# A change to a kernel

A Trainium2 kernel in Tile. Each change is traced through the code before it is run; then its result is given, and at the end why.

## The inputs

From the reference program:

~~~python
D_MODEL = 1024
BATCH = 1
SEQ = 256
DEPTH = 2
HEAD_DIM = 64
BLOCK = 128
A_GROUPS = ((128, 1), (512, 4), (2048, 16))
A_HEADS = 12
A_W = A_HEADS * HEAD_DIM
B_Q_HEADS = 16
B_KV_HEADS = 2
B_WINDOW = 128
B_QW = B_Q_HEADS * HEAD_DIM
B_KVW = B_KV_HEADS * HEAD_DIM
C_HEADS = 8
C_KEY_DIM = 64
C_VAL_DIM = 128
C_CHUNK = 128
C_QK = C_HEADS * C_KEY_DIM
C_V = C_HEADS * C_VAL_DIM
N_BRANCH = 3
D_FF = 2816
ROPE_THETA = 10000.0
LN_EPS = 1e-5
ALPHA = (2.0 * DEPTH) ** 0.25
BETA = (8.0 * DEPTH) ** -0.25
IN_SPLITS = (A_W, A_W, A_W, A_W, A_W, A_W, A_W, A_W, A_W, B_QW, B_KVW, B_KVW, C_QK, C_QK, C_V, C_V, N_BRANCH * D_MODEL)
V_COLS = (2, 5, 8, 11, 14)
IN_COLS = sum(IN_SPLITS)
kernel_name = 'hybrid_dilated_swa_retention_macaron_deepnorm'
_drawn_inputs = setup_inputs
def setup_inputs(seed: int = 0) -> dict:
    key = jax.random.key(seed)
    ks = jax.random.split(key, 20)
    f32 = jnp.float32
    def nrm(k, shape, scale):
        return jax.random.normal(k, shape, f32) * scale
    x = jax.random.normal(ks[0], (BATCH, SEQ, D_MODEL), f32)
    offsets = jax.random.randint(ks[1], (BATCH, 1), 0, 4096, dtype=jnp.int32)
    positions = (jnp.arange(SEQ, dtype=jnp.int32)[None, :] + offsets).astype(jnp.int32)
    col_scale = jnp.concatenate([jnp.full((n,), BETA if i in V_COLS else 1.0, f32) for i, n in enumerate(IN_SPLITS)])
    w_in = nrm(ks[2], (DEPTH, D_MODEL, IN_COLS), D_MODEL ** -0.5) * col_scale
    gate_bias = nrm(ks[3], (DEPTH, N_BRANCH * D_MODEL), 0.02)
    attn_sinks = nrm(ks[4], (DEPTH, B_Q_HEADS), 0.5)
    w_proj_a = nrm(ks[5], (DEPTH, A_W, D_MODEL), BETA * A_W ** -0.5)
    w_proj_b = nrm(ks[6], (DEPTH, B_QW, D_MODEL), BETA * B_QW ** -0.5)
    w_proj_c = nrm(ks[7], (DEPTH, C_V, D_MODEL), BETA * C_V ** -0.5)
    w_out = nrm(ks[8], (DEPTH, D_MODEL, D_MODEL), BETA * D_MODEL ** -0.5)
    ffn1_up = nrm(ks[9], (DEPTH, D_MODEL, 2 * D_FF), D_MODEL ** -0.5)
    ffn1_down = nrm(ks[10], (DEPTH, D_FF, D_MODEL), BETA * D_FF ** -0.5)
    ffn2_up = nrm(ks[11], (DEPTH, D_MODEL, 2 * D_FF), D_MODEL ** -0.5)
    ffn2_down = nrm(ks[12], (DEPTH, D_FF, D_MODEL), BETA * D_FF ** -0.5)
    ln1_g = 1.0 + nrm(ks[13], (DEPTH, D_MODEL), 0.02)
    ln1_b = nrm(ks[14], (DEPTH, D_MODEL), 0.02)
    ln2_g = 1.0 + nrm(ks[15], (DEPTH, D_MODEL), 0.02)
    ln2_b = nrm(ks[16], (DEPTH, D_MODEL), 0.02)
    ln3_g = 1.0 + nrm(ks[17], (DEPTH, D_MODEL), 0.02)
    ln3_b = nrm(ks[18], (DEPTH, D_MODEL), 0.02)
    return {'x': x, 'positions': positions, 'w_in': w_in, 'gate_bias': gate_bias, 'attn_sinks': attn_sinks,
            'w_proj_a': w_proj_a, 'w_proj_b': w_proj_b, 'w_proj_c': w_proj_c, 'w_out': w_out,
            'ffn1_up': ffn1_up, 'ffn1_down': ffn1_down, 'ffn2_up': ffn2_up, 'ffn2_down': ffn2_down,
            'ln1_g': ln1_g, 'ln1_b': ln1_b, 'ln2_g': ln2_g, 'ln2_b': ln2_b, 'ln3_g': ln3_g, 'ln3_b': ln3_b}
def setup_inputs(seed=0):
    import zlib
    import numpy as np
    out = dict(_drawn_inputs(seed))
    spreads = {}
    factors = {'gate_bias': 64.0, 'attn_sinks': 25.19, 'w_proj_a': 4.295, 'w_proj_b': 4.003}
    for name, (base, spread) in spreads.items():
        noise = np.random.default_rng([zlib.crc32(name.encode()), seed]).standard_normal(out[name].shape)
        drawn = base * np.exp(spread * noise) if base else spread * noise
        out[name] = __import__('jax').numpy.asarray(drawn.astype(out[name].dtype))
    for name, factor in factors.items():
        out[name] = (out[name] * factor).astype(out[name].dtype)
    return out
~~~

## The kernel

This version passes the check below. Parts that the changes do not touch are left out, as marked.

~~~python
import math
from collections import deque
from contextlib import ExitStack
import numpy as np
import concourse.bass as bass
import concourse.tile as tile
from concourse import mybir
F32 = mybir.dt.float32
F32R = mybir.dt.float32r
I32 = mybir.dt.int32
AF = mybir.ActivationFunctionType
OP = mybir.AluOpType
PS = bass.MemoryType.PSUM
S, D, DEPTH, DFF = 256, 1024, 2, 2816
NA, HB, HC = 12, 16, 8
ALPHA = float(np.float32((2.0 * DEPTH) ** 0.25))
EPS = float(np.float32(1e-5))
NEG = -1e30
AW = 768
OFF_QB = 9 * AW
OFF_KB = OFF_QB + 1024
OFF_CQ = OFF_KB + 256
OFF_CK = OFF_CQ + 512
OFF_CV = OFF_CK + 512
OFF_CG = OFF_CV + 1024
OFF_G = OFF_CG + 1024
PI_ORDER = np.concatenate([np.arange(0, S, 2), np.arange(1, S, 2)])
def up_cols(j):
    return np.concatenate([np.arange(256 * j, 256 * j + 256), DFF + np.arange(256 * j, 256 * j + 256)])
def a_cols(part, s):
    return part * AW + 256 * s + np.arange(256)
def mixer_chunks():
    out = []
    for n in range(2):
        out.append(("bq", n, OFF_QB + 512 * n + np.arange(512)))
    out.append(("bkv", 0, np.concatenate([OFF_KB + np.arange(256), a_cols(8, 0)])))
    for s in range(3):
        for g in range(3):
            out.append(("aqk", (s, g), np.concatenate([a_cols(3 * g, s), a_cols(3 * g + 1, s)])))
        out.append(("av12", s, np.concatenate([a_cols(2, s), a_cols(5, s)])))
        if s == 1:
            out.append(("av3", 1, np.concatenate([a_cols(8, 1), a_cols(8, 2)])))
    out.append(("cq", 0, OFF_CQ + np.arange(512)))
    out.append(("ck", 0, OFF_CK + np.arange(512)))
    for n in range(2):
        out.append(("cg", n, OFF_CG + 512 * n + np.arange(512)))
    for n in range(2):
        out.append(("cv", n, OFF_CV + 512 * n + np.arange(512)))
    return out
def k_groups(kt):
    r = kt % 4
    return ([(0, r)] if r else []) + [(k, 4) for k in range(r, kt, 4)]
def plan():
    out = []
    std = lambda n: 512 * n + np.arange(512)
    def ffn(w):
        for j in range(11):
            out.append((w + "_up", "up", j, up_cols(j), 8))
        for n in range(2):
            out.append((w + "_down", "down", n, std(n), 22))
    ffn("ffn1")
    for kind, arg, cols in mixer_chunks():
        out.append(("w_in", kind, arg, cols, 8))
    for b, (w, kt) in enumerate((("w_proj_a", 6), ("w_proj_b", 8), ("w_proj_c", 8))):
        for n in range(2):
            out.append(("w_in", "gate", (b, n), OFF_G + 1024 * b + std(n), 8))
        for n in range(2):
            out.append((w, "proj", (b, n), std(n), kt))
    for n in range(2):
        out.append(("w_out", "out", n, std(n), 8))
    ffn("ffn2")
    return out
def unit_order():
    p = plan()
    units, outs = [], []
    for c, (_, kind, _, _, kt) in enumerate(p):
        if kind == "out":
            outs.append(c)
            if len(outs) == 2:
                units += [(c2, k, n) for k, n in k_groups(8) for c2 in outs]
        else:
            units += [(c, k, n) for k, n in k_groups(kt)]
    return p, units
def masks():
    pos = PI_ORDER
# ... lines 86 to 99 left out
def decay():
    f = np.float32
    h = np.arange(HC, dtype=f)
    lg = np.log1p(-np.exp2(f(-5.0) - h))
    i = np.arange(256, dtype=f)
    rel = i[None, :] - np.arange(128, dtype=f)[:, None]
    t = np.exp(lg[:, None, None] * np.maximum(rel, f(0.0)))
    t = np.where(rel >= 0, t, f(0.0)) * f(0.125)
    return np.ascontiguousarray(t.transpose(1, 0, 2)).astype(f)
class Kernel:
    PREP = 3
    STAGE = 3
    def __init__(self, ctx, tc, a):
        self.tc, self.nc, self.a = tc, tc.nc, a
        self.ctx = ctx
        pool = lambda n, **k: ctx.enter_context(tc.tile_pool(name=n, **k))
        self.per = pool("per", bufs=1)
        self.wst = pool("wst", bufs=self.STAGE)
        self.whl = pool("whl", bufs=4)
        self.sml = pool("sml", bufs=4)
        self.acc = pool("acc", bufs=4, space=PS)
        self.pt = pool("pt", bufs=2, space=PS)
        self.p1 = pool("p1", bufs=1, space=PS)
        self.tasks, self.fresh = [[], []], []
        self.waiting = deque()
        self.fast = False
        self.now = 0
    def start(self, gen):
        self.fresh.append(gen)
    def queue(self, gen):
        self.waiting.append((self.now + 2, gen))
    def tick(self, half):
        alive = []
        for g in self.tasks[half]:
            try:
                next(g)
                alive.append(g)
            except StopIteration:
                pass
        if self.waiting and self.waiting[0][0] <= self.now and (half == 1 or self.fast):
            g = self.waiting.popleft()[1]
            next(g)
            alive.append(g)
        self.tasks[half] = alive + self.fresh
        self.fresh = []
        self.now += 1
    def busy(self):
        return self.waiting or self.fresh or self.tasks[0] or self.tasks[1]
    def drain(self):
        while self.busy():
            self.tick(0)
            self.tick(1)
# ... lines 152 to 163 left out
        for c, k, n, _ in self.units:
# ... lines 165 to 169 left out
    def dma_until(self, u):
        while self.dma_next <= min(u, len(self.units) - 1):
            _, _, n, off = self.units[self.dma_next]
            t = self.wst.tile([128, 4, 512], F32, name="ws")
            w = self.a["w"]
            src = bass.AP(tensor=w.tensor, offset=w.offset + off, ap=[[n * 512, 128], [1, n * 512]])
            if self.dma_next:
                self.nc.sync.dma_start(t[:, :n].rearrange("p k n -> p (k n)"), src)
            else:
                for k in range(n):
                    src = bass.AP(tensor=w.tensor, offset=w.offset + off + 512 * k, ap=[[n * 512, 128], [1, 512]])
                    self.nc.sync.dma_start(t[:, k], src)
            self.staged[self.dma_next] = t
            self.dma_next += 1
    def hi_until(self, u):
        while self.hi_next <= min(u, len(self.units) - 1):
            v = self.hi_next
            n = self.units[v][2]
            self.dma_until(v)
            wh = self.whl.tile([128, 4, 512], F32R, name="wh")
            wl = self.whl.tile([128, 4, 512], F32R, name="wl")
            self.ready[v] = (wh, wl)
            if v:
                self.nc.scalar.activation(wh[:, :n], self.staged[v][:, :n], AF.Copy)
            self.hi_next += 1
    def lo_until(self, u):
        self.hi_until(u)
        while self.lo_next <= min(u, len(self.units) - 1):
            v = self.lo_next
            n = self.units[v][2]
            ws = self.staged.pop(v)
            wh, wl = self.ready[v]
            if v:
                self.nc.vector.tensor_tensor(wl[:, :n], ws[:, :n], wh[:, :n].bitcast(F32), op=OP.subtract)
            else:
                for k in range(n):
                    self.split(wh[:, k], wl[:, k], ws[:, k])
            self.lo_next += 1
            self.dma_until(v + self.STAGE)
    def mm_unit(self, u, t):
        nc = self.nc
        c, k0, n, _ = self.units[u]
        ch = self.chunks[c]
        self.fast = ch["kind"] in ("cq", "ck", "cg", "cv") or len(self.waiting) > 0 and self.waiting[0][1].__name__ == "b_item"
        if ch["ps"][t] is None:
            ch["ps"][t] = self.acc.tile([128, 512], F32, name="acc")
        ps = ch["ps"][t]
        wh, wl = self.ready[u]
        if ch["kind"] == "gate" and ch["arg"][1] == 0 and k0 == 0 and t == 0:
            self.drain()
            self.queue_yT(ch["arg"][0], 6 if ch["arg"][0] == 0 else 8)
        ch["left"][t] -= 1
        parts = self.lhs(ch, t)
        for c0, c1, f in parts:
            for k in range(n):
                h, l = f(k0 + k)
                first = k0 + k == 0 and c0 == 0
                last = ch["left"][t] == 0 and k == n - 1
                kw = dict(skip_group_check=len(parts) > 1)
                nc.tensor.matmul(ps[:, c0:c1], l, wh[:, k, c0:c1], start=first, stop=False, **kw)
                nc.tensor.matmul(ps[:, c0:c1], h, wl[:, k, c0:c1], start=False, stop=False, **kw)
                nc.tensor.matmul(ps[:, c0:c1], h, wh[:, k, c0:c1], start=False, stop=last, **kw)
        if ch["left"][t] == 0:
            getattr(self, "done_" + ch["kind"])(ch, t, ps)
            ch["ps"][t] = None
    def lhs(self, ch, t):
        kind = ch["kind"]
        def nat(hi, lo):
            return lambda k: (hi(k)[:, 128 * t:128 * t + 128], lo(k)[:, 128 * t:128 * t + 128])
        def perm(v):
            return v.rearrange("p (a c) -> p c a", c=2)[:, t]
# ... lines 241 to 248 left out
        else:
            f = nat(lambda k: self.xT[0][:, k, :], lambda k: self.xT[1][:, k, :])
            p = lambda k: (perm(self.xT[0][:, k, :]), perm(self.xT[1][:, k, :]))
            if kind in ("aqk", "av12", "av3"):
                f = p
            elif kind == "bkv":
                return [(0, 256, f), (256, 512, p)]
        return [(0, 512, f)]
    def setup(self):
        nc, a = self.nc, self.a
        self.x = [self.per.tile([128, 1024], F32, name=f"x{t}") for t in range(2)]
        for t in range(2):
            nc.scalar.dma_start(self.x[t], a["x"][128 * t:128 * t + 128])
        self.dma_until(self.STAGE - 1)
        self.ident = self.per.tile([128, 128], F32, name="ident")
        nc.scalar.dma_start(self.ident, a["ident"])
        self.xT = [self.per.tile([128, 8, 256], F32R, name=f"xT{i}") for i in range(2)]
        self.mask = self.per.tile([128, 1280], F32, name="mask")
        self.g = self.per.tile([128, 1024], F32, name="gain")
        self.b = self.per.tile([128, 1024], F32, name="bias")
        self.sink = self.per.tile([128, DEPTH, HB], F32, name="sink")
        self.nhalf = self.per.tile([128, 4], F32, name="nhalf")
        nc.vector.memset(self.nhalf, -0.5)
        self.cos = self.per.tile([128, 4, 32], F32, name="cos")
        self.sin = self.per.tile([128, 4, 64], F32, name="sin")
        self.st = [self.per.tile([128, 2, 6], F32, name=f"st{t}") for t in range(2)]
    def late_setup(self):
        nc, a = self.nc, self.a
        nc.scalar.dma_start(self.mask, a["mask"])
        sk = a["attn_sinks"]
        nc.scalar.dma_start(self.sink, bass.AP(tensor=sk.tensor, offset=sk.offset, ap=[[0, 128], [HB, DEPTH], [1, HB]]))
        with ExitStack() as c:
            p = c.enter_context(self.tc.tile_pool(name="trig", bufs=1))
            pos = p.tile([128, 4], I32, name="pos")
            nc.scalar.dma_start(pos, a["pos"])
            inv = p.tile([128, 32], F32, name="inv")
            iv = a["inv"]
            nc.scalar.dma_start(inv, bass.AP(tensor=iv.tensor, offset=iv.offset, ap=[[0, 128], [1, 32]]))
            pf = p.tile([128, 4], F32, name="pf")
            nc.vector.tensor_copy(pf, pos)
            ang = p.tile([128, 4, 32], F32, name="ang")
            for j in range(4):
                nc.vector.tensor_scalar(ang[:, j], inv, pf[:, j:j + 1], None, op0=OP.mult)
            n = p.tile([128, 4, 32], F32, name="n")
            nc.vector.tensor_scalar(n, ang, float(1.0 / (2.0 * math.pi)), None, op0=OP.mult)
            nc.vector.tensor_scalar(n, n, 12582912.0, None, op0=OP.add)
            nc.vector.tensor_scalar(n, n, 12582912.0, None, op0=OP.subtract)
            rest = 2.0 * math.pi
            for bits in (7, 7, 7, 24):
                e = math.floor(math.log2(rest))
                q = 2.0 ** (e - bits + 1)
                part = round(rest / q) * q if bits == 24 else math.floor(rest / q) * q
                rest -= part
                nc.vector.scalar_tensor_tensor(ang, n, -float(part), ang, op0=OP.mult, op1=OP.add)
            lim = 3.1415925
            nc.vector.tensor_scalar(ang, ang, lim, -lim, op0=OP.min, op1=OP.max)
            nc.scalar.activation(self.sin[:, :, 32:64], ang, AF.Sin)
            neg = p.tile([128, 4, 32], F32, name="neg")
            nc.vector.tensor_scalar(neg, ang, -1.0, None, op0=OP.mult)
            nc.vector.tensor_tensor(ang, ang, neg, op=OP.max)
            nc.vector.tensor_scalar(ang, ang, -1.0, math.pi / 2.0, op0=OP.mult, op1=OP.add)
            nc.scalar.activation(self.cos, ang, AF.Sin)
            nc.vector.tensor_scalar(self.sin[:, :, 0:32], self.sin[:, :, 32:64], -1.0, None, op0=OP.mult)
    def load_gain(self, which, l):
        nc = self.nc
        for t, n in ((self.g, "g"), (self.b, "b")):
            v = self.a[f"ln{which}_{n}"]
            nc.sync.dma_start(t, bass.AP(tensor=v.tensor, offset=v.offset + l * D, ap=[[0, 128], [1, D]]))
    def split(self, hi, lo, ps):
        self.nc.scalar.activation(hi, ps, AF.Copy)
        self.nc.vector.tensor_tensor(lo, ps, hi.bitcast(F32), op=OP.subtract)
    def x_transposes(self, t):
        nc = self.nc
        for j in range(2):
            ps = self.pt.tile([128, 4, 128], F32, name="T")
            for k in range(4):
                c = 512 * j + 128 * k
                nc.tensor.transpose(ps[:, k], self.x[t][:, c:c + 128], self.ident)
            sl = lambda v: v[:, 4 * j:4 * j + 4, 128 * t:128 * t + 128]
            self.split(sl(self.xT[0]), sl(self.xT[1]), ps)
    def residual(self, t, n, ps, scale):
        nc = self.nc
        xs = self.x[t][:, 512 * n:512 * n + 512]
        nc.vector.scalar_tensor_tensor(xs, xs, scale, ps, op0=OP.mult, op1=OP.add)
        nc.vector.bn_stats(self.st[t][:, n], xs)
    def norm(self, t, eps):
        nc = self.nc
        mv = self.sml.tile([128, 2], F32, name="mv")
        nc.vector.bn_aggr(mv, self.st[t])
        rs = self.sml.tile([128, 1], F32, name="rs")
# ... lines 339 to 345 left out
    def done_up(self, ch, t, ps):
        nc, j = self.nc, ch["arg"]
        sa = self.fp.tile([128, 256], F32, name="sa", bufs=2)
        nc.scalar.activation(sa, ps[:, :256], AF.Silu)
        if t == 0:
            self.h = self.fp.tile([128, 2, 256], F32, name="h", bufs=2)
        nc.vector.tensor_tensor(self.h[:, t], sa, ps[:, 256:], op=OP.mult)
        if t == 1:
            self.start(self.h_transposes(j, self.h))
    def h_transposes(self, j, h):
        nc = self.nc
        ps = self.pt.tile([128, 2, 256], F32, name="T")
        for b in range(2):
            for t in range(2):
                nc.tensor.transpose(ps[:, b, 128 * t:128 * t + 128], h[:, t, 128 * b:128 * b + 128], self.ident)
        self.split(self.hT[0][:, 2 * j:2 * j + 2], self.hT[1][:, 2 * j:2 * j + 2], ps)
        yield
    def done_down(self, ch, t, ps):
        n = ch["arg"]
        self.residual(t, n, ps, 2.0 * ALPHA)
        if n == 1:
            self.norm(t, 4.0 * EPS)
    def rope(self, dst, ps, trig, heads):
        nc = self.nc
        cos, sin = self.cos[:, trig], self.sin[:, trig]
        w = 64 * heads
        t1 = self.mp.tile([128, 512], F32, name="rt", bufs=2)
        t2 = self.mp.tile([128, 512], F32, name="rt", bufs=2)
        v = lambda x: x.rearrange("p (h d) -> p h d", d=64)
        hv = lambda x, i: v(x)[:, :, 32 * i:32 * i + 32]
        u = lambda x: x.rearrange("p (h d) -> p h d", d=32)
        nc.vector.tensor_tensor(u(t1[:, :w]), u(ps), cos[:, None, :].to_broadcast([128, 2 * heads, 32]), op=OP.mult)
        for i in range(2):
            nc.vector.tensor_tensor(hv(t2[:, :w], i), hv(ps, 1 - i),
                                    sin[:, None, 32 * i:32 * i + 32].to_broadcast([128, heads, 32]), op=OP.mult)
        nc.vector.tensor_tensor(dst, t1[:, :w], t2[:, :w], op=OP.add)
    def qk_task(self, ro, slab, t, srcs):
        nc = self.nc
        ps = self.pt.tile([128, 4, 128], F32, name="T")
        for i, c in enumerate(srcs):
            nc.tensor.transpose(ps[:, i], c, self.ident)
        nc.scalar.activation(slab[:, :len(srcs), 128 * t:128 * t + 128], ps[:, :len(srcs)], AF.Copy)
        yield
    def roped(self, ch, t, ps, trig, slab):
        ro = self.mp.tile([128, 512], F32, name="ro", bufs=2)
        self.rope(ro, ps, trig, 8)
        self.start(self.qk_task(ro, slab, t, [ro[:, 128 * b:128 * b + 128] for b in range(4)]))
    def new_slab(self):
        return self.mp.tile([128, 4, 256], F32, name="slab", bufs=6)
    def done_aqk(self, ch, t, ps):
        s, g = ch["arg"]
        if t == 0:
            self.aqk[s, g] = self.new_slab()
        self.roped(ch, t, ps, 2 + t, self.aqk[s, g])
    def va(self, s):
        if s not in self.av:
            self.av[s] = self.mp.tile([128, 3, 2, 256], F32, name="va", bufs=2)
        return self.av[s]
    def done_av12(self, ch, t, ps):
        s = ch["arg"]
        self.nc.scalar.activation(self.va(s)[:, 0:2, t], ps.rearrange("p (g c) -> p g c", g=2), AF.Copy)
        if t == 1 and s != 1:
            self.queue_a(s)
    def done_av3(self, ch, t, ps):
        for s in (1, 2):
            self.nc.scalar.activation(self.va(s)[:, 2, t], ps[:, 256 * s - 256:256 * s], AF.Copy)
        if t == 1:
            self.queue_a(1)
    def done_bkv(self, ch, t, ps):
        nc = self.nc
        nc.scalar.activation(self.va(0)[:, 2, t], ps[:, 256:], AF.Copy)
        if t == 0:
            self.kb = self.mp.tile([128, 2, 256], F32, name="kb", bufs=1)
            self.vb = self.mp.tile([128, 2, 128], F32, name="vb", bufs=1)
        nc.scalar.activation(self.vb[:, t], ps[:, 128:256], AF.Copy)
        ro = self.mp.tile([128, 512], F32, name="ro", bufs=2)
        self.rope(ro[:, :128], ps[:, :128], t, 2)
        nc.vector.tensor_copy(ro[:, 128:384].rearrange("p (g r d) -> p g r d", g=2, r=2),
                              ro[:, :128].rearrange("p (g d) -> p g d", g=2)[:, :, None, :].to_broadcast([128, 2, 2, 64]))
        self.start(self.qk_task(ro, self.kb, t, [ro[:, 128:256], ro[:, 256:384]]))
        if t == 1:
            for n in range(2):
                for h in range(8):
                    self.queue(self.b_item(n, h))
    def queue_a(self, s):
        for h in range(4):
            for t in range(2):
                self.queue(self.a_item(s, h, t))
    def at(self):
        return self.mp.tile([128, 512], F32, name="at", bufs=4)
    def transpose_p(self, P, n):
        nc = self.nc
        ps = self.pt.tile([128, 512], F32, name="T")
        for i in range(n):
            nc.tensor.transpose(ps[:, 128 * i:128 * i + 128], P[:, 128 * i:128 * i + 128], self.ident)
        T = self.at()
        nc.scalar.activation(T[:, :128 * n], ps[:, :128 * n], AF.Copy)
        return T
    def a_item(self, s, h, t):
        nc = self.nc
        if h == 0 and t == 0:
            self.a_den[s] = self.sml.tile([128, 2, 4], F32, name="aden", bufs=2)
            if s == 0:
                self.y[0] = self.mp.tile([128, 2, 1024], F32, name="y", bufs=3)
        den = self.a_den[s]
        r = slice(64 * (h % 2), 64 * (h % 2) + 64)
        b = h // 2
        tq = slice(128 * t, 128 * t + 128)
        Sp = self.p1.tile([128, 512], F32, name="S")
        for g in range(3):
            k = self.aqk[s, g]
            dst, keys = ((slice(0, 256), slice(0, 256)), (slice(256, 384), tq), (slice(384, 512), tq))[g]
            nc.tensor.matmul(Sp[:, dst], k[r, b, tq], k[r, 2 + b, keys], start=True, stop=True)
        P = self.at()
        mx = self.sml.tile([128, 1], F32, name="mx")
        nc.vector.tensor_tensor_reduce(out=P, in0=Sp, in1=self.mask[:, 512 * t:512 * t + 512], op0=OP.add, op1=OP.max,
                                       scale=1.0, scalar=-3e38, accum_out=mx)
        nc.vector.tensor_scalar(mx, mx, -0.125, None, op0=OP.mult)
        nc.scalar.activation(P, P, AF.Exp, bias=mx, scale=0.125, accum_out=den[:, t, h:h + 1])
        yield
        T = self.transpose_p(P, 4)
        yield
        if h == 0 and t == 0:
            self.a_u[s] = self.p1.tile([128, 2, 4, 64], F32, name="U")
        U = self.a_u[s]
        v = self.av[s][:, :, :, 64 * h:64 * h + 64]
        for i, (g, kt) in enumerate(((0, 0), (0, 1), (1, t), (2, t))):
            nc.tensor.matmul(U[:, t, h], T[:, 128 * i:128 * i + 128], v[:, g, kt], start=i == 0, stop=i == 3)
        if h == 3 and t == 1:
            rd = self.sml.tile([128, 2, 4], F32, name="ard", bufs=2)
            nc.vector.reciprocal(rd, den)
            for tt in range(2):
                nc.vector.tensor_tensor(self.y[0][:, tt, 256 * s:256 * s + 256].rearrange("p (h d) -> p h d", d=64),
                                        U[:, tt], rd[:, tt, :, None].to_broadcast([128, 4, 64]), op=OP.mult)
        yield
    def done_bq(self, ch, t, ps):
        n = ch["arg"]
        if t == 0:
            self.bq[n] = self.new_slab()
        self.roped(ch, t, ps, t, self.bq[n])
    def b_item(self, n, h):
        nc, l = self.nc, self.layer
        q = h // 4
        if h == 0 and n == 0:
            self.y[1] = self.mp.tile([128, 2, 1024], F32, name="y", bufs=3)
        if h % 4 == 0:
            self.b_den[n, q] = self.sml.tile([128, 2, 4], F32, name="bden", bufs=2)
            self.b_es[n, q] = self.sml.tile([128, 2, 4], F32, name="bes", bufs=2)
        den, es = self.b_den[n, q], self.b_es[n, q]
        r = slice(64 * (h % 2), 64 * (h % 2) + 64)
        Q, K = self.bq[n][r, h // 2], self.kb[r, n]
        Sp = self.p1.tile([128, 512], F32, name="S")
        nc.tensor.matmul(Sp[:, 0:128], Q[:, 0:128], K[:, 0:128], start=True, stop=True)
        nc.tensor.matmul(Sp[:, 128:384], Q[:, 128:256], K, start=True, stop=True)
        P = self.at()
        mx = self.sml.tile([128, 2], F32, name="bmx")
        cols = (slice(0, 128), slice(128, 384))
        mask = (self.mask[:, 1152:1280], self.mask[:, 1024:1280])
        for t in range(2):
            nc.vector.tensor_tensor_reduce(out=P[:, cols[t]], in0=Sp[:, cols[t]],
                                           in1=mask[t], op0=OP.add, op1=OP.max, scale=1.0, scalar=-3e38, accum_out=mx[:, t:t + 1])
        sk = self.sink[:, l, 8 * n + h:8 * n + h + 1]
        nc.vector.tensor_scalar(mx, mx, 0.125, sk, op0=OP.mult, op1=OP.max)
        nm = self.sml.tile([128, 2], F32, name="bnm")
        nc.vector.tensor_scalar(nm, mx, -1.0, None, op0=OP.mult)
        for t in range(2):
            nc.scalar.activation(P[:, cols[t]], P[:, cols[t]], AF.Exp, bias=nm[:, t:t + 1], scale=0.125,
                                 accum_out=den[:, t, h % 4:h % 4 + 1])
        nc.scalar.activation(es[:, :, h % 4], mx, AF.Exp, bias=sk, scale=-1.0)
        yield
        T = self.transpose_p(P, 3)
        yield
        if h % 4 == 0:
            self.b_u[n, q] = self.p1.tile([128, 2, 4, 64], F32, name="U")
        U = self.b_u[n, q]
        v = self.vb[:, :, 64 * n:64 * n + 64]
        nc.tensor.matmul(U[:, 0, h % 4], T[:, 0:128], v[:, 0], start=True, stop=True)
        nc.tensor.matmul(U[:, 1, h % 4], T[:, 128:256], v[:, 0], start=True, stop=False)
        nc.tensor.matmul(U[:, 1, h % 4], T[:, 256:384], v[:, 1], start=False, stop=True)
        if h % 4 == 3:
            nc.vector.tensor_tensor(den, den, es, op=OP.add)
            rd = self.sml.tile([128, 2, 4], F32, name="brd", bufs=2)
            nc.vector.reciprocal(rd, den)
            for t in range(2):
                c0 = 512 * n + 256 * q
                nc.vector.tensor_tensor(self.y[1][:, t, c0:c0 + 256].rearrange("p (h d) -> p h d", d=64),
                                        U[:, t], rd[:, t, :, None].to_broadcast([128, 4, 64]), op=OP.mult)
        yield
    def done_cq(self, ch, t, ps):
        if t == 0:
            self.cqk = [self.new_slab(), None]
        self.roped(ch, t, ps, t, self.cqk[0])
    def done_ck(self, ch, t, ps):
        if t == 0:
            self.cqk[1] = self.new_slab()
        self.roped(ch, t, ps, t, self.cqk[1])
        if t == 1:
            self.dec = []
            for i in range(2):
                d = self.new_slab()
                self.nc.gpsimd.dma_start(d, self.a["decay"][:, 4 * i:4 * i + 4])
                self.dec.append(d)
    def done_cg(self, ch, t, ps):
        n = ch["arg"]
        if n == 0 and t == 0:
            self.y[2] = self.mp.tile([128, 2, 1024], F32, name="y", bufs=3)
        self.nc.scalar.activation(self.y[2][:, t, 512 * n:512 * n + 512], ps, AF.Silu)
    def done_cv(self, ch, t, ps):
        n = ch["arg"]
        if t == 0:
            self.cv[n] = self.mp.tile([128, 2, 512], F32, name="va", bufs=2)
        self.nc.scalar.activation(self.cv[n][:, t], ps, AF.Copy)
        if t == 1:
            for h in range(4):
                self.queue(self.c_item(4 * n + h))
    def c_item(self, h):
        nc = self.nc
        r = slice(64 * (h % 2), 64 * (h % 2) + 64)
        Q, K = self.cqk[0][r, h // 2], self.cqk[1][r, h // 2]
        Sp = self.p1.tile([128, 512], F32, name="S")
        nc.tensor.matmul(Sp[:, 0:256], K[:, 0:128], Q, start=True, stop=True)
        nc.tensor.matmul(Sp[:, 256:384], K[:, 128:256], Q[:, 128:256], start=True, stop=True)
        A = self.at()
        dec = self.dec[h // 4][:, h % 4]
        nc.vector.tensor_tensor(A[:, 0:256], Sp[:, 0:256], dec, op=OP.mult)
        nc.vector.tensor_tensor(A[:, 256:384], Sp[:, 256:384], dec[:, 0:128], op=OP.mult)
        yield
        if h % 2 == 0:
            self.c_u = self.p1.tile([128, 2, 2, 128], F32, name="U")
        U = self.c_u
        v = self.cv[h // 4][:, :, 128 * (h % 4):128 * (h % 4) + 128]
        nc.tensor.matmul(U[:, 0, h % 2], A[:, 0:128], v[:, 0], start=True, stop=True)
        nc.tensor.matmul(U[:, 1, h % 2], A[:, 128:256], v[:, 0], start=True, stop=False)
        nc.tensor.matmul(U[:, 1, h % 2], A[:, 256:384], v[:, 1], start=False, stop=True)
        if h % 2 == 1:
            st = self.sml.tile([128, 4, 6], F32, name="cst", bufs=2)
            mv = self.sml.tile([128, 4, 2], F32, name="cmv", bufs=2)
            for i in range(4):
                nc.vector.bn_stats(st[:, i], U[:, i // 2, i % 2])
                nc.vector.bn_aggr(mv[:, i], st[:, i:i + 1])
            rs = self.sml.tile([128, 4], F32, name="crs", bufs=2)
            nc.vector.tensor_scalar(rs, mv[:, :, 1], EPS, None, op0=OP.add)
            nc.gpsimd.tensor_tensor(rs, rs, self.nhalf, op=OP.pow)
            z = self.y[2].rearrange("p t (h d) -> p t h d", d=128)[:, :, h - 1:h + 1]
            for i in range(4):
                nc.vector.scalar_tensor_tensor(z[:, i // 2, i % 2], U[:, i // 2, i % 2], mv[:, i, 0:1],
                                               z[:, i // 2, i % 2], op0=OP.subtract, op1=OP.mult)
            for t in range(2):
                nc.vector.tensor_tensor(z[:, t], z[:, t], rs[:, 2 * t:2 * t + 2, None].to_broadcast([128, 2, 128]),
                                        op=OP.mult)
        yield
    def queue_yT(self, br, nb):
        self.yT[br] = []
        for j in range(0, nb, 4):
            self.yT[br].append(tuple(self.mp.tile([128, 4, 256], F32R, name="slab", bufs=6) for _ in range(2)))
        for half in range(2):
            self.tasks[half].append(self.yT_task(br, range(2 * half, nb, 4)))
    def yT_task(self, br, blocks):
        nc = self.nc
        for b in blocks:
            ps = self.pt.tile([128, 2, 256], F32, name="T")
            for i in range(2):
                for t in range(2):
                    if br == 0:
                        dst = ps[:, i].rearrange("p (a c) -> p c a", c=2)[:, t]
                    else:
                        dst = ps[:, i, 128 * t:128 * t + 128]
                    nc.tensor.transpose(dst, self.y[br][:, t, 128 * (b + i):128 * (b + i) + 128], self.ident)
            hi, lo = self.yT[br][b // 4]
            self.split(hi[:, b % 4:b % 4 + 2], lo[:, b % 4:b % 4 + 2], ps)
            yield
    def done_gate(self, ch, t, ps):
        nc, (br, n), l = self.nc, ch["arg"], ch["layer"]
        if t == 0:
            gb = self.a["gate_bias"]
            self.gb = self.mp.tile([128, 512], F32, name="rt", bufs=2)
            nc.sync.dma_start(self.gb, bass.AP(tensor=gb.tensor, offset=gb.offset + l * 3 * D + br * D + 512 * n,
                                               ap=[[0, 128], [1, 512]]))
        g = self.at()
        self.gate[n, t] = g
        nc.vector.tensor_tensor(g, ps, self.gb, op=OP.add)
        nc.scalar.activation(g, g, AF.Sigmoid)
    def done_proj(self, ch, t, ps):
        nc, (br, n) = self.nc, ch["arg"]
        sl = slice(512 * n, 512 * n + 512)
        if br == 0 and n == 0 and t == 0:
            self.m = self.mp.tile([128, 2, 1024], F32, name="y", bufs=3)
        g = self.gate[n, t]
        m = self.m[:, t, sl]
        if br == 0:
            nc.vector.tensor_tensor(m, ps, g, op=OP.mult)
        else:
            nc.vector.tensor_tensor(g, ps, g, op=OP.mult)
            nc.vector.tensor_tensor(m, m, g, op=OP.add)
        if br == 2:
            if t == 0:
                self.mT.append(tuple(self.mp.tile([128, 4, 256], F32R, name="slab", bufs=6) for _ in range(2)))
            if t == 1:
                self.start(self.mT_task(n))
    def mT_task(self, n):
        nc = self.nc
        for b in range(0, 4, 2):
            ps = self.pt.tile([128, 2, 256], F32, name="T")
            for i in range(2):
                for t in range(2):
                    c = 512 * n + 128 * (b + i)
                    nc.tensor.transpose(ps[:, i, 128 * t:128 * t + 128], self.m[:, t, c:c + 128], self.ident)
            hi, lo = self.mT[n]
            self.split(hi[:, b:b + 2], lo[:, b:b + 2], ps)
        yield
    def done_out(self, ch, t, ps):
        n = ch["arg"]
        self.residual(t, n, ps, ALPHA)
        if n == 1:
            self.norm(t, EPS)
    def open_phase(self, kind, l):
        es = ExitStack()
        if kind == "ffn":
            self.fp = es.enter_context(self.tc.tile_pool(name="ffn", bufs=1, reuse_waits="tile"))
            self.hT = [self.fp.tile([128, 22, 256], F32R, name=f"hT{i}") for i in range(2)]
        else:
            self.mp = es.enter_context(self.tc.tile_pool(name="mix", bufs=1, reuse_waits="tile"))
# ... lines 668 to 672 left out
    def run(self):
        self.build_units()
        self.setup()
        W = 3
        which = {"ffn1": 1, "mix": 2, "ffn2": 3}
        phases = []
        for u, (c, _, _, _) in enumerate(self.units):
# ... lines 680 to 683 left out
        for i, ((l, name), s, e) in enumerate(phases):
            es = self.open_phase("mix" if name == "mix" else "ffn", l)
            if i == 0:
                self.x_transposes(0)
# ... lines 688 to 690 left out
            for u in (s, s + 1):
                self.mm_unit(u, 0)
            if i == 0:
                self.late_setup()
            self.hi_until(s + W)
            if i:
                self.x_transposes(1)
            self.mm_unit(s + 2, 0)
            self.lo_until(s + W)
            self.load_gain(which[name], l)
            for j in range(W):
                self.mm_unit(s + j, 1)
                self.tick(1)
# ... lines 704 to 729 left out
    def phase_name(self, c):
        g = self.chunks[c]["gemm"]
        return g[:4] if g.startswith("ffn") else "mix"
def build(tc, a):
    with ExitStack() as ctx:
        k = Kernel(ctx, tc, a)
        ctx.enter_context(tc.manual_schedule())
        k.run()
# ... lines 738 to 748 left out
    pos = get("positions").astype(np.int32).reshape(S)
# ... lines 750 to 761 left out
def INV_FREQ():
    return np.power(np.float32(10000.0), -np.arange(32, dtype=np.float32) / np.float32(32)).astype(np.float32)
def kernel(**inputs):
# ... lines 765 to 768 left out
    for name, v in host_arrays(inputs).items():
        arrays[f"in_{name}_dram"] = v
        aps[name] = nc.dram_tensor(f"in_{name}_dram", v.shape, mybir.dt.from_np(v.dtype), kind="ExternalInput").ap()
    aps["out"] = nc.dram_tensor("out_0_dram", (1, S, D), F32, kind="ExternalOutput").ap()
# ... lines 773 to 777 left out
~~~

## The check

Each version is built for the chip and then run in the instruction-level simulator with its race detector on. The run must end, and the outputs must be finite and agree with the reference within bounds. A version can fail by a data race, a semaphore race, a deadlock, NaN or inf, wrong values, a read of memory that it has not written, or a refusal by the build. The simulator fills memory that was never written with NaN and refuses most reads of bytes that still belong to an earlier tile. Tile gives a tile its slot at its first write; tiles of one tag take their slots in the order in which the code first writes them, while other ready work may be reordered; a deadlock over slots is found when the kernel is built.

## Change 1, to the kernel above

~~~diff
--- before.py
+++ after.py
@@ -34,18 +34,18 @@
     for n in range(2):
         out.append(("bq", n, OFF_QB + 512 * n + np.arange(512)))
     out.append(("bkv", 0, np.concatenate([OFF_KB + np.arange(256), a_cols(8, 0)])))
+    out.append(("cq", 0, OFF_CQ + np.arange(512)))
+    out.append(("ck", 0, OFF_CK + np.arange(512)))
+    for n in range(2):
+        out.append(("cv", n, OFF_CV + 512 * n + np.arange(512)))
     for s in range(3):
         for g in range(3):
             out.append(("aqk", (s, g), np.concatenate([a_cols(3 * g, s), a_cols(3 * g + 1, s)])))
         out.append(("av12", s, np.concatenate([a_cols(2, s), a_cols(5, s)])))
         if s == 1:
             out.append(("av3", 1, np.concatenate([a_cols(8, 1), a_cols(8, 2)])))
-    out.append(("cq", 0, OFF_CQ + np.arange(512)))
-    out.append(("ck", 0, OFF_CK + np.arange(512)))
     for n in range(2):
         out.append(("cg", n, OFF_CG + 512 * n + np.arange(512)))
-    for n in range(2):
-        out.append(("cv", n, OFF_CV + 512 * n + np.arange(512)))
     return out
 def k_groups(kt):
     r = kt % 4
@@ -61,7 +61,7 @@
     ffn("ffn1")
     for kind, arg, cols in mixer_chunks():
         out.append(("w_in", kind, arg, cols, 8))
-    for b, (w, kt) in enumerate((("w_proj_a", 6), ("w_proj_b", 8), ("w_proj_c", 8))):
+    for b, w, kt in ((1, "w_proj_b", 8), (2, "w_proj_c", 8), (0, "w_proj_a", 6)):
         for n in range(2):
             out.append(("w_in", "gate", (b, n), OFF_G + 1024 * b + std(n), 8))
         for n in range(2):
@@ -109,6 +109,7 @@
 class Kernel:
     PREP = 3
     STAGE = 3
+    SLABS = 8
     def __init__(self, ctx, tc, a):
         self.tc, self.nc, self.a = tc, tc.nc, a
         self.ctx = ctx
@@ -210,7 +211,7 @@
         nc = self.nc
         c, k0, n, _ = self.units[u]
         ch = self.chunks[c]
-        self.fast = ch["kind"] in ("cq", "ck", "cg", "cv") or len(self.waiting) > 0 and self.waiting[0][1].__name__ == "b_item"
+        self.fast = len(self.waiting) > 4
         if ch["ps"][t] is None:
             ch["ps"][t] = self.acc.tile([128, 512], F32, name="acc")
         ps = ch["ps"][t]
@@ -257,15 +258,15 @@
     def setup(self):
         nc, a = self.nc, self.a
         self.x = [self.per.tile([128, 1024], F32, name=f"x{t}") for t in range(2)]
-        for t in range(2):
-            nc.scalar.dma_start(self.x[t], a["x"][128 * t:128 * t + 128])
-        self.dma_until(self.STAGE - 1)
         self.ident = self.per.tile([128, 128], F32, name="ident")
         nc.scalar.dma_start(self.ident, a["ident"])
+        nc.sync.dma_start(self.x[0][:, :512], a["x"][:128, :512])
+        nc.scalar.dma_start(self.x[0][:, 512:], a["x"][:128, 512:])
+        self.dma_until(1)
+        nc.scalar.dma_start(self.x[1], a["x"][128:])
+        self.dma_until(self.STAGE - 1)
         self.xT = [self.per.tile([128, 8, 256], F32R, name=f"xT{i}") for i in range(2)]
         self.mask = self.per.tile([128, 1280], F32, name="mask")
-        self.g = self.per.tile([128, 1024], F32, name="gain")
-        self.b = self.per.tile([128, 1024], F32, name="bias")
         self.sink = self.per.tile([128, DEPTH, HB], F32, name="sink")
         self.nhalf = self.per.tile([128, 4], F32, name="nhalf")
         nc.vector.memset(self.nhalf, -0.5)
@@ -273,47 +274,50 @@
         self.sin = self.per.tile([128, 4, 64], F32, name="sin")
         self.st = [self.per.tile([128, 2, 6], F32, name=f"st{t}") for t in range(2)]
     def late_setup(self):
-        nc, a = self.nc, self.a
-        nc.scalar.dma_start(self.mask, a["mask"])
-        sk = a["attn_sinks"]
-        nc.scalar.dma_start(self.sink, bass.AP(tensor=sk.tensor, offset=sk.offset, ap=[[0, 128], [HB, DEPTH], [1, HB]]))
-        with ExitStack() as c:
-            p = c.enter_context(self.tc.tile_pool(name="trig", bufs=1))
-            pos = p.tile([128, 4], I32, name="pos")
-            nc.scalar.dma_start(pos, a["pos"])
-            inv = p.tile([128, 32], F32, name="inv")
-            iv = a["inv"]
-            nc.scalar.dma_start(inv, bass.AP(tensor=iv.tensor, offset=iv.offset, ap=[[0, 128], [1, 32]]))
-            pf = p.tile([128, 4], F32, name="pf")
-            nc.vector.tensor_copy(pf, pos)
-            ang = p.tile([128, 4, 32], F32, name="ang")
-            for j in range(4):
-                nc.vector.tensor_scalar(ang[:, j], inv, pf[:, j:j + 1], None, op0=OP.mult)
-            n = p.tile([128, 4, 32], F32, name="n")
-            nc.vector.tensor_scalar(n, ang, float(1.0 / (2.0 * math.pi)), None, op0=OP.mult)
-            nc.vector.tensor_scalar(n, n, 12582912.0, None, op0=OP.add)
-            nc.vector.tensor_scalar(n, n, 12582912.0, None, op0=OP.subtract)
-            rest = 2.0 * math.pi
-            for bits in (7, 7, 7, 24):
-                e = math.floor(math.log2(rest))
-                q = 2.0 ** (e - bits + 1)
-                part = round(rest / q) * q if bits == 24 else math.floor(rest / q) * q
-                rest -= part
-                nc.vector.scalar_tensor_tensor(ang, n, -float(part), ang, op0=OP.mult, op1=OP.add)
-            lim = 3.1415925
-            nc.vector.tensor_scalar(ang, ang, lim, -lim, op0=OP.min, op1=OP.max)
-            nc.scalar.activation(self.sin[:, :, 32:64], ang, AF.Sin)
-            neg = p.tile([128, 4, 32], F32, name="neg")
-            nc.vector.tensor_scalar(neg, ang, -1.0, None, op0=OP.mult)
-            nc.vector.tensor_tensor(ang, ang, neg, op=OP.max)
-            nc.vector.tensor_scalar(ang, ang, -1.0, math.pi / 2.0, op0=OP.mult, op1=OP.add)
-            nc.scalar.activation(self.cos, ang, AF.Sin)
-            nc.vector.tensor_scalar(self.sin[:, :, 0:32], self.sin[:, :, 32:64], -1.0, None, op0=OP.mult)
-    def load_gain(self, which, l):
-        nc = self.nc
+        nc, a, p = self.nc, self.a, self.fp
+        sk, iv = a["attn_sinks"], a["inv"]
+        pos = p.tile([128, 4], I32, name="pos")
+        inv = p.tile([128, 32], F32, name="inv")
+        q = nc.gpsimd
+        q.dma_start(pos, a["pos"])
+        q.dma_start(inv, bass.AP(tensor=iv.tensor, offset=iv.offset, ap=[[0, 128], [1, 32]]))
+        q.dma_start(self.sink, bass.AP(tensor=sk.tensor, offset=sk.offset, ap=[[0, 128], [HB, DEPTH], [1, HB]]))
+        q.dma_start(self.mask, a["mask"])
+        for _ in range(6):
+            yield
+        pf = p.tile([128, 4], F32, name="pf")
+        ang = p.tile([128, 4, 32], F32, name="ang")
+        n = p.tile([128, 4, 32], F32, name="n")
+        nc.vector.tensor_copy(pf, pos)
+        for j in range(4):
+            nc.vector.tensor_scalar(ang[:, j], inv, pf[:, j:j + 1], None, op0=OP.mult)
+        yield
+        nc.vector.tensor_scalar(n, ang, float(1.0 / (2.0 * math.pi)), None, op0=OP.mult)
+        nc.vector.tensor_scalar(n, n, 12582912.0, None, op0=OP.add)
+        nc.vector.tensor_scalar(n, n, 12582912.0, None, op0=OP.subtract)
+        yield
+        rest = 2.0 * math.pi
+        for bits in (7, 7, 7, 24):
+            u = 2.0 ** (math.floor(math.log2(rest)) - bits + 1)
+            part = round(rest / u) * u if bits == 24 else math.floor(rest / u) * u
+            rest -= part
+            nc.vector.scalar_tensor_tensor(ang, n, -float(part), ang, op0=OP.mult, op1=OP.add)
+        yield
+        lim = 3.1415925
+        nc.vector.tensor_scalar(ang, ang, lim, -lim, op0=OP.min, op1=OP.max)
+        nc.scalar.activation(self.sin[:, :, 32:64], ang, AF.Sin)
+        nc.vector.tensor_scalar(n, ang, -1.0, None, op0=OP.mult)
+        nc.vector.tensor_tensor(ang, ang, n, op=OP.max)
+        yield
+        nc.vector.tensor_scalar(ang, ang, -1.0, math.pi / 2.0, op0=OP.mult, op1=OP.add)
+        nc.scalar.activation(self.cos, ang, AF.Sin)
+        nc.vector.tensor_scalar(self.sin[:, :, 0:32], self.sin[:, :, 32:64], -1.0, None, op0=OP.mult)
+        yield
+    def load_gain(self, which, l, tiles):
+        self.g, self.b = tiles
         for t, n in ((self.g, "g"), (self.b, "b")):
             v = self.a[f"ln{which}_{n}"]
-            nc.sync.dma_start(t, bass.AP(tensor=v.tensor, offset=v.offset + l * D, ap=[[0, 128], [1, D]]))
+            self.nc.gpsimd.dma_start(t, bass.AP(tensor=v.tensor, offset=v.offset + l * D, ap=[[0, 128], [1, D]]))
     def split(self, hi, lo, ps):
         self.nc.scalar.activation(hi, ps, AF.Copy)
         self.nc.vector.tensor_tensor(lo, ps, hi.bitcast(F32), op=OP.subtract)
@@ -391,7 +395,9 @@
         self.rope(ro, ps, trig, 8)
         self.start(self.qk_task(ro, slab, t, [ro[:, 128 * b:128 * b + 128] for b in range(4)]))
     def new_slab(self):
-        return self.mp.tile([128, 4, 256], F32, name="slab", bufs=6)
+        return self.mp.tile([128, 4, 256], F32, name="slab", bufs=self.SLABS)
+    def new_y(self):
+        return self.mp.tile([128, 2, 1024], F32, name="y", bufs=3)
     def done_aqk(self, ch, t, ps):
         s, g = ch["arg"]
         if t == 0:
@@ -413,10 +419,11 @@
             self.queue_a(1)
     def done_bkv(self, ch, t, ps):
         nc = self.nc
-        nc.scalar.activation(self.va(0)[:, 2, t], ps[:, 256:], AF.Copy)
         if t == 0:
+            self.y[0] = self.new_y()
             self.kb = self.mp.tile([128, 2, 256], F32, name="kb", bufs=1)
             self.vb = self.mp.tile([128, 2, 128], F32, name="vb", bufs=1)
+        nc.scalar.activation(self.y[0][:, t, 768:], ps[:, 256:], AF.Copy)
         nc.scalar.activation(self.vb[:, t], ps[:, 128:256], AF.Copy)
         ro = self.mp.tile([128, 512], F32, name="ro", bufs=2)
         self.rope(ro[:, :128], ps[:, :128], t, 2)
@@ -445,8 +452,6 @@
         nc = self.nc
         if h == 0 and t == 0:
             self.a_den[s] = self.sml.tile([128, 2, 4], F32, name="aden", bufs=2)
-            if s == 0:
-                self.y[0] = self.mp.tile([128, 2, 1024], F32, name="y", bufs=3)
         den = self.a_den[s]
         r = slice(64 * (h % 2), 64 * (h % 2) + 64)
         b = h // 2
@@ -468,9 +473,12 @@
         if h == 0 and t == 0:
             self.a_u[s] = self.p1.tile([128, 2, 4, 64], F32, name="U")
         U = self.a_u[s]
-        v = self.av[s][:, :, :, 64 * h:64 * h + 64]
         for i, (g, kt) in enumerate(((0, 0), (0, 1), (1, t), (2, t))):
-            nc.tensor.matmul(U[:, t, h], T[:, 128 * i:128 * i + 128], v[:, g, kt], start=i == 0, stop=i == 3)
+            if s == 0 and g == 2:
+                v = self.y[0][:, kt, 768 + 64 * h:832 + 64 * h]
+            else:
+                v = self.av[s][:, g, kt, 64 * h:64 * h + 64]
+            nc.tensor.matmul(U[:, t, h], T[:, 128 * i:128 * i + 128], v, start=i == 0, stop=i == 3)
         if h == 3 and t == 1:
             rd = self.sml.tile([128, 2, 4], F32, name="ard", bufs=2)
             nc.vector.reciprocal(rd, den)
@@ -482,12 +490,12 @@
         n = ch["arg"]
         if t == 0:
             self.bq[n] = self.new_slab()
+            if n == 0:
+                self.y[1] = self.new_y()
         self.roped(ch, t, ps, t, self.bq[n])
     def b_item(self, n, h):
         nc, l = self.nc, self.layer
         q = h // 4
-        if h == 0 and n == 0:
-            self.y[1] = self.mp.tile([128, 2, 1024], F32, name="y", bufs=3)
         if h % 4 == 0:
             self.b_den[n, q] = self.sml.tile([128, 2, 4], F32, name="bden", bufs=2)
             self.b_es[n, q] = self.sml.tile([128, 2, 4], F32, name="bes", bufs=2)
@@ -546,12 +554,15 @@
                 self.nc.gpsimd.dma_start(d, self.a["decay"][:, 4 * i:4 * i + 4])
                 self.dec.append(d)
     def done_cg(self, ch, t, ps):
+        nc, n = self.nc, ch["arg"]
+        z = self.mp.tile([128, 512], F32, name="rt", bufs=2)
+        nc.scalar.activation(z, ps, AF.Silu)
+        y = self.y[2][:, t, 512 * n:512 * n + 512]
+        nc.vector.tensor_tensor(y, y, z, op=OP.mult)
+    def done_cv(self, ch, t, ps):
         n = ch["arg"]
         if n == 0 and t == 0:
-            self.y[2] = self.mp.tile([128, 2, 1024], F32, name="y", bufs=3)
-        self.nc.scalar.activation(self.y[2][:, t, 512 * n:512 * n + 512], ps, AF.Silu)
-    def done_cv(self, ch, t, ps):
-        n = ch["arg"]
+            self.y[2] = self.new_y()
         if t == 0:
             self.cv[n] = self.mp.tile([128, 2, 512], F32, name="va", bufs=2)
         self.nc.scalar.activation(self.cv[n][:, t], ps, AF.Copy)
@@ -586,23 +597,22 @@
             rs = self.sml.tile([128, 4], F32, name="crs", bufs=2)
             nc.vector.tensor_scalar(rs, mv[:, :, 1], EPS, None, op0=OP.add)
             nc.gpsimd.tensor_tensor(rs, rs, self.nhalf, op=OP.pow)
-            z = self.y[2].rearrange("p t (h d) -> p t h d", d=128)[:, :, h - 1:h + 1]
+            r = self.y[2].rearrange("p t (h d) -> p t h d", d=128)[:, :, h - 1:h + 1]
             for i in range(4):
-                nc.vector.scalar_tensor_tensor(z[:, i // 2, i % 2], U[:, i // 2, i % 2], mv[:, i, 0:1],
-                                               z[:, i // 2, i % 2], op0=OP.subtract, op1=OP.mult)
-            for t in range(2):
-                nc.vector.tensor_tensor(z[:, t], z[:, t], rs[:, 2 * t:2 * t + 2, None].to_broadcast([128, 2, 128]),
-                                        op=OP.mult)
-        yield
+                nc.vector.tensor_scalar(r[:, i // 2, i % 2], U[:, i // 2, i % 2], mv[:, i, 0:1], rs[:, i:i + 1],
+                                        op0=OP.subtract, op1=OP.mult)
+        yield
+    def pair(self):
+        return tuple(self.mp.tile([128, 4, 256], F32R, name="slab", bufs=self.SLABS) for _ in range(2))
     def queue_yT(self, br, nb):
-        self.yT[br] = []
-        for j in range(0, nb, 4):
-            self.yT[br].append(tuple(self.mp.tile([128, 4, 256], F32R, name="slab", bufs=6) for _ in range(2)))
+        self.yT[br] = {}
         for half in range(2):
             self.tasks[half].append(self.yT_task(br, range(2 * half, nb, 4)))
     def yT_task(self, br, blocks):
         nc = self.nc
         for b in blocks:
+            if b // 4 not in self.yT[br]:
+                self.yT[br][b // 4] = self.pair()
             ps = self.pt.tile([128, 2, 256], F32, name="T")
             for i in range(2):
                 for t in range(2):
@@ -628,20 +638,23 @@
     def done_proj(self, ch, t, ps):
         nc, (br, n) = self.nc, ch["arg"]
         sl = slice(512 * n, 512 * n + 512)
-        if br == 0 and n == 0 and t == 0:
-            self.m = self.mp.tile([128, 2, 1024], F32, name="y", bufs=3)
+        if br == 1 and n == 0 and t == 0:
+            self.m = self.new_y()
         g = self.gate[n, t]
         m = self.m[:, t, sl]
-        if br == 0:
+        if br == 1:
             nc.vector.tensor_tensor(m, ps, g, op=OP.mult)
         else:
             nc.vector.tensor_tensor(g, ps, g, op=OP.mult)
             nc.vector.tensor_tensor(m, m, g, op=OP.add)
-        if br == 2:
+        if br == 0:
             if t == 0:
-                self.mT.append(tuple(self.mp.tile([128, 4, 256], F32R, name="slab", bufs=6) for _ in range(2)))
+                self.mT.append(self.pair())
             if t == 1:
                 self.start(self.mT_task(n))
+                if n == 1:
+                    self.load_gain(2, ch["layer"], [self.mp.tile([128, 1024], F32, name="slab", bufs=self.SLABS)
+                                                    for _ in range(2)])
     def mT_task(self, n):
         nc = self.nc
         for b in range(0, 4, 2):
@@ -691,13 +704,14 @@
             for u in (s, s + 1):
                 self.mm_unit(u, 0)
             if i == 0:
-                self.late_setup()
+                self.start(self.late_setup())
             self.hi_until(s + W)
             if i:
                 self.x_transposes(1)
             self.mm_unit(s + 2, 0)
             self.lo_until(s + W)
-            self.load_gain(which[name], l)
+            if name != "mix":
+                self.load_gain(which[name], l, [self.fp.tile([128, 1024], F32, name=f"gain{j}") for j in range(2)])
             for j in range(W):
                 self.mm_unit(s + j, 1)
                 self.tick(1)
~~~

### Trace

1. Hunks in order.
 - `mixer_chunks`: cq, ck, cv move ahead of the aqk chunks; cg is now last.
 - `plan`: branch order becomes 1, 2, 0.
 - `SLABS = 8`: tag "slab" goes from 6 to 8 slots.
 - `fast`: now `len(self.waiting) > 4`.
 - `setup`: x loads split and reordered; gain and bias leave `per`.
 - `late_setup`: becomes a generator with tiles in `self.fp`, DMAs on gpsimd.
 - `load_gain`: takes its tiles, DMAs on gpsimd.
 - `done_bkv`, `a_item`: the third-group V of s=0 sits in `y[0][:, t, 768:]`.
 - `done_bq`: makes `y[1]`. `done_cv`: makes `y[2]`.
 - `done_cg`: multiplies into `y[2]` through an "rt" tile.
 - `c_item`: normalizes from PSUM straight into `y[2]`.
 - `queue_yT`, `yT_task`: pairs made lazily in a dict.
 - `done_proj`: m starts at br 1, mT at br 0, gain tiles in "slab".
 - `run`: starts `late_setup`, loads gains for ffn phases only.

2. Setup. `x[0]` is written by two DMAs over columns 0:512 and 512:1024, and `x[1]` by one, so all bytes read by `x_transposes` have a writer. `late_setup` writes `cos`, `sin`, `sink` and `mask` over about a dozen resumptions inside ffn1. That phase has 11 x 2 up units plus the down units, so it ends well before the first `rope`. `pos` and `inv` are written by DMA before `tensor_copy` and `tensor_scalar` read them, and `n` is rewritten before the `max` uses it. This closes.

3. Space. "slab" gains 2 x 4 KiB in the mix pool while `per` loses 2 x 4 KiB. The ffn pool takes the 8 KiB of gains, and the trig tiles that used to sit above it. Growth is about nil.

4. The y tag, 3 slots. First writes are `y[0]` (bkv), `y[1]` (a b_item with h=3), `y[2]` (a c_item with h=1), then m at proj of branch 1. Do columns 768:1024 of `y[0]` collide with results? Results go to `256 * s` up to column 767, and `queue_yT(0, 6)` reads columns 0:767 only. m needs `y[1]` free; its transposes run during the two gate chunks before. This closes.

5. The slab tag. First writes: bq0, bq1, cq, dec0, dec1, ck, a00, a01 fill eight. a02 and a10 follow the b_items' first stages; a11 to a21 follow the c_items; a22 follows the a_items of s=0. Then yT[1] and yT[2] take eight, yT[0] reuses yT[1]'s slots, and mT[0] and the gains reuse yT[2]'s. The gain DMA is coded before the first write of mT[1], which then needs yT[0]; its matmuls are already coded. This closes.

6. `c_item` operands. `mv[:, i, 0:1]` and `rs[:, i:i + 1]` are two F32 per-partition scalars, which the Trainium skill's VectorE page allows when they share a dtype. GpSimd touches only SBUF (`rs`, `nhalf`). One input is in PSUM. Legal. `done_cg` reads `y[2]` after all eight heads wrote it. This closes.

7. Items now run in a different sequence. b_items (16) are queued at bkv t=1, and c_items follow right behind in the same FIFO. The main unit loop is among the left-out lines of `run`; the printed head loop calls `self.tick(1)` after `mm_unit(s + j, 1)`, so one tick per half and unit is used for the count. Number units after bkv as u1, u2 and so on: cq u1-2, ck u3-4, cv0 u5-6, cv1 u7-8, aqk from u9.
 - u1: the ready time `now + 2` allows one pop, leaving 15.
 - u2 to u5: two pops each, leaving 13, 11, 9, 7.
 - u6: one pop, leaving 6; four c_items join, 10; one pop, 9.
 - u7: leaves 7. u8: pop to 6, four join, 10, pop to 9. Fifteen items are popped.
 - u9: 9 > 4, so `fast` holds. b16 (n=1, h=7) is popped at tick 0 and c0 at tick 1.

8. va tag, 2 slots: cv0, cv1, then va(0). c3 is popped at u11 and reads cv0 at u12; va(0) is first written in `done_av12` at u16. cv1 is last read near u15, va(1) at u24. This closes.

9. The tag "U" in `p1` has one slot (`bufs=1`). Do U tiles of neighbouring items overlap? `b_item` has two yields before U: scores, then `T = self.transpose_p(P, 3)`, then `nc.tensor.matmul(U[:, 0, h % 4], ...)`. An item is resumed only on its own half. b16, started at u9 tick 0, transposes at u10 tick 0 and reaches U at u11 tick 0.
 `c_item` has one yield before `self.c_u = self.p1.tile(...)`. c0, started at u9 tick 1, reaches U at u10 tick 1. That is one tick earlier than b16.

10. The order in code at that point:
 - u10 tick 1: b15 (h=6) writes `U[:, :, 2]` of `b_u[1, 1]`.
 - the same tick: c0 makes a new U and issues `nc.tensor.matmul(U[:, 0, h % 2], A[:, 0:128], v[:, 0], ...)`.
 - u11 tick 0: b16 (h=7) writes `U[:, :, 3]` of the old tile, and VectorE then reads all of it.
 The c0 matmul needs the only U slot. That slot is released after the last accessors of `b_u[1, 1]`, which are b16's matmuls and the VectorE multiplies behind them. b16's matmuls stand behind c0's on TensorE, whose matmuls run in program order, as the Trainium skill's TensorE page states. `tc.manual_schedule()` is entered in `build`, so the code's order is taken as the queue's order. The wait closes on itself.

11. Does the finding hang on parity? If b16 fell on tick 1, c0 would fall on the next unit's tick 0 while `fast` holds, again one tick later, and its U still two ticks after its start against four for b16. Only a gap of two ticks or more would save it; at u9 nine items wait. In the earlier order the c_items came after the cg chunks, and a_items and b_items share the same depth, so no short item directly followed a long one. c to a later in the phase is the harmless direction, short before long.

12. Remaining: `yT` dict keys 0 and 1 suit a `k // 4` index, but `lhs` for proj is left out. The gains of the mix phase are loaded before `done_out` calls `norm`.

13. Weighing: slab, y, va and space close. The single U slot does not: c0's first write of U precedes b16's use of the older U in code, on the same in-order engine. That should show as a slot cycle found when the kernel is built. The residual doubt is the unprinted tick loop and whether the builder reorders TensorE work. The forecast is a deadlock.

Verdict before the run: it deadlocks (chance of passing: 14 in 100).

### Result

The version deadlocked.

~~~text
DeadlockException: Deadlock detected!
Tile ws_2533 (needed by I-2534, InstDMACopy from kernel.py::178) is waiting for a slot of tag 'ws' (without tag= or offset=, a tile's tag is its name) of pool 'wst' (bufs=3); all of that tag's slots are held by ws_2308, ws_2385, ws_2460.
Tile U_2522 (needed by I-2523, InstMatmult from kernel.py::588) is waiting for a slot of tag 'U' (without tag= or offset=, a tile's tag is its name) of pool 'p1' (bufs=1); all of that tag's slots are held by U_2443.
If the tiles on a line above must be live at the same time, raise bufs= for their tag or give some of them another tag.
  line 787, in kernel: with tile.TileContext(nc) as tc:
~~~

## Trying a fix

Step 10 found it: U_2522, needed by matmul I-2523, is the c_item tile that waits for the sole slot of 'U' in p1, held by U_2443, the last b_item's tile. The repair here gives c_item the long items' depth; acc, pt and p1 already fill eight PSUM banks.

~~~diff
--- before.py
+++ after.py
@@ -582,4 +582,5 @@
         nc.vector.tensor_tensor(A[:, 256:384], Sp[:, 256:384], dec[:, 0:128], op=OP.mult)
         yield
+        yield
         if h % 2 == 0:
             self.c_u = self.p1.tile([128, 2, 2, 128], F32, name="U")
~~~

With two yields before U, c0 reaches it at u11 tick 1, after b16 at tick 0, so start order becomes U order. The new risk is tag "at": A lives a unit longer, yet the count at the handover peaks at four, its bufs. cv1 is last read near u16, while va(0) takes cv0's slot and va(1) comes at u24. The ws line is likely only a consequence. The unprinted loop is the main doubt. Chance of passing: 87 in 100.

The patched version passed the check.

The run confirms that one more yield per c_item, which is one unit or two of the trace's ticks, closes the order and that the four "at" slots suffice; the patched version was not run on a chip. The patch cures the fault for the check and keeps the change's order. It gives up one unit of each A tile's slack. The u numbers rest on the left-out tick loop. Dropping a yield in `b_item` is another place to mend, untested.

## Why change 1 failed

In a one-slot tag, the next tile's first write waits for every use of the older tile, so none of those uses may stand behind that write on the same in-order queue, or depend on an instruction that does. The rule comes from `bufs=1`, `manual_schedule` and the TensorE page's program order. Before the change, the cq, ck and cg chunks stood between the last a_items and the c_items, so the longer items had finished.

On a chip. The build stops while the instructions are being ordered, so no program exists and nothing reaches a chip.

The trace in hindsight. The forecast was right. Steps 9 and 10 decided it, on step 7's count: one pop, eight, then two each at u6, u7 and u8 make fifteen b_items, leaving b16 for u9 tick 0 and c0 for u9 tick 1. Steps 7, 9 and 10 rest on the left-out tick loop of `run` and on `manual_schedule` keeping code order; the result supports both, though the message prints no unit numbers. No reordering of TensorE work broke the cycle. The `ws` line was not foreseen; it is likely a consequence, since the patched version passes with that tag untouched. The slab, y, va and space closes of steps 3, 4, 5 and 8 agree with that pass, which changed none of those tags.

To carry over. When a change queues one kind of generator task directly behind another and both use a one-slot tag, count the yields before each first write of that tag. A shorter task started one tick behind a longer one can ask for the slot before the older tile's last use has been issued.
